# A change to a kernel

A Trainium2 kernel in Tile. Each change is traced through the code before it is run; then its result is given, and at the end why.

## The inputs

From the reference program:

~~~python
D_MODEL = 2048
BATCH = 1
SEQ = 256
DEPTH = 2
MIX_WIDTH = 2048
CONV_WIDTH = 1024
CONV_KERNEL = 31
MOBA_HEADS = 8
MOBA_HEAD_DIM = 128
MOBA_WIDTH = MOBA_HEADS * MOBA_HEAD_DIM
MOBA_BLOCK = 256
MOBA_TOPK = 3
MOBA_QCHUNK = 32
EVEN_IN = 3 * CONV_WIDTH + 4 * MOBA_WIDTH
DSA_HEADS = 16
DSA_HEAD_DIM = 128
DSA_WIDTH = DSA_HEADS * DSA_HEAD_DIM
Q_LORA = 512
KV_LORA = 256
IDX_HEADS = 16
IDX_DIM = 64
DSA_TOPK_MAX = 256
DSA_QCHUNK = 128
ODD_IN = Q_LORA + KV_LORA + IDX_DIM + IDX_HEADS + DSA_WIDTH
N_EVEN = (DEPTH + 1) // 2
N_ODD = DEPTH // 2
EPS = 1e-6
DEPTH_2 = 1
N_DN_HEADS = 8
DN_HEAD_DIM = 128
DN_WIDTH = N_DN_HEADS * DN_HEAD_DIM
N_FOURIER_GROUPS = 8
FOURIER_GROUP_DIM = 128
FOURIER_WIDTH = N_FOURIER_GROUPS * FOURIER_GROUP_DIM
CONV_WIDTH_2 = 5
CHUNK = 64
D_FF = 4 * D_MODEL
N_BRANCHES = 2
SPLIT_SIZES = (DN_WIDTH, DN_WIDTH, DN_WIDTH, DN_WIDTH, FOURIER_WIDTH, 4 * N_DN_HEADS, N_BRANCHES * D_MODEL)
IN_WIDTH = int(sum(SPLIT_SIZES))
def setup_inputs(seed=0):
    out = dict(first_inputs(seed))
    for name, value in second_inputs(seed + 1).items():
        if name != "x":
            out[name + "_2"] = value
    return out
def setup_inputs(seed=0):
    import zlib
    import numpy as np
    out = dict(_drawn_inputs(seed))
    spreads = {}
    factors = {'even_norm': 7.755,
     'even_b_glu': 8.0,
     'even_b_dw': 6.25,
     'even_conv_ln_g': 8.0,
     'even_conv_ln_b': 8.0,
     'even_b_pw': 7.255,
     'odd_norm': 4.294,
     'odd_q_norm': 5.846,
     'odd_kv_norm': 8.0,
     'odd_ik_ln_g': 5.805,
     'odd_ik_ln_b': 6.809,
     'g_mix_2': 4.341,
     'g_dn_head_2': 22.498,
     'g_mlp_2': 12.021,
     'g_final_2': 8.425}
    for name, (base, spread) in spreads.items():
        noise = np.random.default_rng([zlib.crc32(name.encode()), seed]).standard_normal(out[name].shape)
        drawn = base * np.exp(spread * noise) if base else spread * noise
        out[name] = jnp.asarray(drawn.astype(out[name].dtype))
    for name, factor in factors.items():
        out[name] = (out[name] * factor).astype(out[name].dtype)
    return out
~~~

## The kernel

This version passes the check below. Parts that the changes do not touch are left out, as marked.

~~~python
import math
from functools import partial
from contextlib import ExitStack
import numpy as np
import concourse.bass as bass
import concourse.tile as tile
from concourse import mybir
from concourse._compat import with_exitstack
F32 = mybir.dt.float32
F32R = mybir.dt.float32r
BF16 = mybir.dt.bfloat16
AF = mybir.ActivationFunctionType
ALU = mybir.AluOpType
AX = mybir.AxisListType
PSUM = bass.MemoryType.PSUM
P = 128
T = 256
D = 2048
EPS = 1e-6
EPS2 = 128 * EPS * EPS
NEG = -1e30
GONE = -3e38
RK, RB = 2, 5
WK, WB = 2, 3
PACE = 1.4
DB = 7
PACE2 = 0.57
Y1, Y2 = 8, 8
ORD = ((0, 1, 2, 3), (4, 5, 6, 7, 8, 9))
COLS = [
    ("even_norm", 16), ("b_glu", 16), ("b_dw", 8), ("ln_g", 8), ("ln_b", 8), ("b_pw", 8),
    ("odd_norm", 16), ("q_norm", 4), ("kv_norm", 2), ("ik_g", 1), ("ik_b", 1),
    ("final_norm", 16), ("g_mix", 16), ("g_mlp", 16), ("g_head", 1), ("w_dw", 248), ("conv_w", 120),
]
COL_AT = {}
_n = 0
for _k, _w in COLS:
    COL_AT[_k] = (_n, _w)
    _n += _w
NCOLS = _n
@with_exitstack
def body(ctx: ExitStack, tc: tile.TileContext, I, out, stop=None, dbg=None):
    nc = tc.nc
    cst = ctx.enter_context(tc.tile_pool(name="cst", bufs=1))
    wp = ctx.enter_context(tc.tile_pool(name="wp", bufs=3))
    act = ctx.enter_context(tc.tile_pool(name="act", bufs=4))
    tmp = ctx.enter_context(tc.tile_pool(name="tmp", bufs=2))
    pan = ctx.enter_context(tc.tile_pool(name="pan", bufs=2, space=PSUM))
    pms = ctx.enter_context(tc.tile_pool(name="pms", bufs=4, space=PSUM))
    g0 = cst.tile([P, 16], F32, name="g0")
    with tc.high_priority():
        nc.sync.dma_start(g0, I["cols"][:, 0:16])
    cols = cst.tile([P, NCOLS], F32, name="cols")
    nc.gpsimd.dma_start(cols, I["cols"])
    kons = cst.tile([P, 128 + 384], F32, name="kons")
    nc.gpsimd.dma_start(kons, I["kons"])
    ident = kons[:, 0:128]
    cmask = kons[:, 128:512]
    ones = cst.tile([P, P], F32, name="ones")
    nc.vector.memset(ones, 1.0)
    eps = cst.tile([P, 1], F32, name="eps")
    nc.vector.memset(eps, EPS)
    eps2 = cst.tile([P, 1], F32, name="eps2")
    nc.vector.memset(eps2, EPS2)
    def col(name, j, n=1):
        o, _ = COL_AT[name]
        return cols[:, o + j : o + j + n]
    blk = ExitStack()
    b1 = blk.enter_context(tc.tile_pool(name="b1", bufs=1))
    xres = b1.tile([P, 2, D], F32, name="xres")
    def ms(name, tag="ms"):
        return pms.tile([P, 512], F32, name=name, tag=tag, bufs=2)
    def mb(name):
        return ms(name, "mb")
    def ps_panel(name):
        return pan.tile([P, 2, 512], F32, name=name, tag="pan")
    aside, due = [], [0.0]
    def split_w(raw, nk, ncol, name):
        with tc.high_priority():
            hi = wp.tile([P, WK, 512], F32R, name=f"wh_{name}", tag="wh", bufs=WB)
            lo = wp.tile([P, WK, 512], F32R, name=f"wl_{name}", tag="wl", bufs=WB)
            h, l = hi[:, :nk, :ncol], lo[:, :nk, :ncol]
            nc.scalar.copy(h, raw)
            sub = nc.vector.tensor_sub(l, raw, h.bitcast(F32))
        if aside:
            with tc.issue_after(sub.ins):
                due[0] += PACE * nk
                while aside and due[0] >= 1:
                    due[0] -= 1
                    aside.pop(0)()
        if behind:
            with tc.issue_after(sub.ins):
                run_behind(PACE2 * nk)
        return h, l
    behind, paid = [], [0.0]
    def run_behind(us=None):
        paid[0] += us or 0
        while behind and (us is None or paid[0] > 0):
            try:
                paid[0] -= next(behind[0])
            except StopIteration:
                behind.pop(0)
        if not behind:
            paid[0] = 0.0
    def finish_aside():
        while aside:
            aside.pop(0)()
    uid = [0]
    here = [b1]
    def gemm(W, c0, ncol, kts, xs, mode, ps, before=None):
        n = len(kts)
        at = 0
        rk = 2 if before else RK
        for s in range(0, n, rk):
            grp = kts[s : s + rk]
            uid[0] += 1
            if before and s % 4 == 0:
                before(s // 4)
            with tc.high_priority():
                raw = wp.tile([P, RK, 512], F32, name=f"wr_{uid[0]}", tag="wr", bufs=RB)
                nc.sync.dma_start(
                    raw[:, : len(grp), :ncol],
                    W[grp[0] * P : (grp[-1] + 1) * P, c0 : c0 + ncol].rearrange(
                        "(k p) c -> p k c", p=P
                    ),
                )
            for u in range(0, len(grp), WK):
                sub = grp[u : u + WK]
                wh, wl = split_w(raw[:, u : u + len(sub), :ncol], len(sub), ncol, f"{uid[0]}_{u}")
                for k, kt in enumerate(sub):
                    xh, xl = xs(kt)
                    first, last = at == 0, at == n - 1
                    at += 1
                    if mode == "A":
                        for tt in range(2):
                            o = ps[:, tt, :ncol]
                            t0, t1 = tt * P, (tt + 1) * P
                            nc.tensor.matmul(o, xh[:, t0:t1], wh[:, k, :], start=first, stop=False)
                            nc.tensor.matmul(o, xh[:, t0:t1], wl[:, k, :], start=False, stop=False)
                            nc.tensor.matmul(o, xl[:, t0:t1], wh[:, k, :], start=False, stop=last)
                    else:
                        for j in range((ncol + P - 1) // P):
                            m = min(P, ncol - j * P)
                            o = ps[:m, j // 2, (j % 2) * T : (j % 2 + 1) * T]
                            c = slice(j * P, j * P + m)
                            st = first and j % 2 == 0
                            nc.tensor.matmul(o, wh[:, k, c], xh, start=st, stop=False, skip_group_check=True)
                            nc.tensor.matmul(o, wh[:, k, c], xl, start=False, stop=False, skip_group_check=True)
                            nc.tensor.matmul(o, wl[:, k, c], xh, start=False, stop=last, skip_group_check=True)
    def panel_pair(name, dt=F32R, tag="x"):
        h = act.tile([P, 4, T], dt, name=f"{name}h", tag=f"{tag}h")
        l = act.tile([P, 4, T], dt, name=f"{name}l", tag=f"{tag}l")
        return h, l
    def lookup(pairs):
        return lambda kt: (pairs[kt // 4][0][:, kt % 4, :], pairs[kt // 4][1][:, kt % 4, :])
    def split(hi, lo, src):
        nc.scalar.copy(hi, src)
        nc.vector.tensor_sub(lo, src, hi.bitcast(F32))
    def rsqrt_of(o, ss, n, add=EPS):
        uid[0] += 1
        w = ss.shape[1]
        pool = here[0] if w > 2 else tmp
        a = pool.tile([P, w], F32, name=f"rs_{uid[0]}", tag=f"rs{w}", bufs=1 if w > 2 else 2)
        nc.scalar.activation(o, ss, AF.Abs_reciprocal_sqrt, scale=1.0 / n, bias=eps if add == EPS else eps2)
        nc.vector.scalar_tensor_tensor(a, ss, n * add, o, ALU.add, ALU.mult)
        nc.vector.scalar_tensor_tensor(a, a, -0.5 / n, o, ALU.mult, ALU.mult)
        nc.vector.scalar_tensor_tensor(o, a, 1.5, o, ALU.add, ALU.mult)
    def row_bcast(r, name):
        rb = cst.tile([P, 512], F32, name=name, tag="rbc", bufs=2)
        ps = ms(f"{name}_ps")
        for tt in range(2):
            dg = tmp.tile([P, P], F32, name=f"{name}_dg{tt}", tag="dg")
            nc.vector.tensor_scalar(dg, ident, r[:, tt : tt + 1], None, op0=ALU.mult)
            nc.tensor.matmul(ps[:, tt * P : (tt + 1) * P], ones, dg, start=True, stop=True)
        nc.scalar.copy(rb[:, 0:T], ps[:, 0:T])
        nc.scalar.copy(rb[:, T : 2 * T], ps[:, 0:T])
        return rb
    def mul_rows(o, ps, rb):
        with tc.high_priority():
            nc.vector.tensor_tensor(
                o.rearrange("p (a b) t -> p a (b t)", a=2), ps, rb[:, None, :].to_broadcast([P, 2, 512]), op=ALU.mult
            )
# ... lines 183 to 199 left out
    def attend(name, qT, kT, v0, v1, bias, scale):
# ... lines 201 to 203 left out
        S = b1.tile([P, 384], F32, name=f"{name}_S", tag="att_s", bufs=2)
        nc.vector.tensor_add(S, s[:, 0:384], bias)
        m = b1.tile([P, 8], F32, name=f"{name}_m", tag="att_m", bufs=2)
        cut = (slice(0, 128), slice(128, 384))
        for tt in range(2):
            nc.vector.tensor_reduce(m[:, tt : tt + 1], S[:, cut[tt]], AX.X, ALU.max)
# ... lines 210 to 221 left out
        PT = b1.tile([P, 384], F32, name=f"{name}_PT", tag="att_p", bufs=2)
# ... lines 223 to 227 left out
    def out_proj(W, kts, xs, name, gain, res, old=None):
        old = old or (lambda tt, p: res[:, tt, p * 512 : (p + 1) * 512])
        ss = cst.tile([P, 2, 4], F32, name=f"{name}_ss", tag="ss", bufs=2)
        pairs = []
        for p in range(4):
            ps = ps_panel(f"{name}_{p}")
            gemm(W, p * 512, 512, kts, xs, "A", ps)
            c = slice(p * 512, (p + 1) * 512)
            for tt in range(2):
                nc.vector.tensor_add(res[:, tt, c], ps[:, tt, :], old(tt, p))
                sq = tmp.tile([P, 512], BF16, name=f"{name}_sq{p}{tt}", tag="sq")
                nc.scalar.activation(sq, res[:, tt, c], AF.Square, accum_out=ss[:, tt, p : p + 1])
            pr = panel_pair(f"{name}_x{p}")
            transposed_pair(pr, [res[:, 0, c], res[:, 1, c]], gain, 4 * p, 4)
            pairs.append(pr)
        return pairs, ss
    def rstd_of(ss, name, n=D):
        t = cst.tile([P, 2], F32, name=f"{name}_sum", tag="rsum", bufs=2)
        r = cst.tile([P, 2], F32, name=f"{name}_r", tag=f"{name}_r")
        nc.vector.tensor_reduce(t, ss, AX.X, ALU.add)
        rsqrt_of(r, t, n)
        return r
    def done(name, srcs):
        if stop == name:
            for o, s in srcs:
                nc.sync.dma_start(o, s)
            return True
        return False
    start = ExitStack()
    e0 = start.enter_context(tc.tile_pool(name="ev0", bufs=1))
    xp = []
    acc = e0.tile([P, 4, T], F32, name="sumsq")
    def load_x(p):
        raw = e0.tile([P, 4, T], F32, name=f"xraw{p}", tag="xraw", bufs=4)
        pr = panel_pair(f"x0_{p}")
        with tc.high_priority():
            nc.sync.dma_start(raw, I["xT"][:, 4 * p : 4 * p + 4, :])
            for j in range(4):
                g = g0[:, 4 * p + j : 4 * p + j + 1]
                nc.scalar.activation(pr[0][:, j, :], raw[:, j, :], AF.Copy, scale=g)
                nc.vector.scalar_tensor_tensor(
                    pr[1][:, j, :], raw[:, j, :], g, pr[0][:, j, :].bitcast(F32), ALU.mult, ALU.subtract
                )
        xp.append(pr)
        if p == 0:
            nc.scalar.activation(acc, raw, AF.Square)
        else:
            sq = e0.tile([P, 4, T], F32, name=f"xsq{p}", tag="xsq", bufs=2)
            nc.scalar.activation(sq, raw, AF.Square)
            nc.gpsimd.tensor_add(acc, acc, sq)
    K16 = list(range(16))
    xs = lookup(xp)
# ... lines 280 to 284 left out
    rb = cst.tile([P, 512], F32, name="ev_rb", tag="rbc", bufs=2)
    rsqrt_of(rb[:, 0:T], ps[:, 0:T], D)
    nc.scalar.copy(rb[:, T : 2 * T], rb[:, 0:T])
    rt = cst.tile([P, 2], F32, name="ev_rt")
# ... lines 289 to 294 left out
    with tc.tile_pool(name="ev", bufs=2) as ev:
        W = I["even_w_in"]
        u, cacc = [], []
        def tap(o, i, w):
            nc.vector.scalar_tensor_tensor(o, i, col("w_dw", w), o, ALU.mult, ALU.add)
        for p in range(2):
            ps = ps_a0 if p == 0 else ps_panel(f"aval{p}")
            if p:
                gemm(W, p * 512, 512, K16, xs, "B", ps)
            uv = ev.tile([P, 4, T], F32, name=f"u{p}", tag="u")
# ... lines 305 to 307 left out
            sg = ev.tile([P, 4, T], F32, name=f"sg{p}", tag="sg", bufs=1)
# ... lines 309 to 311 left out
            for j in range(4):
                nc.vector.scalar_tensor_tensor(
                    uv[:, j, :], uv[:, j, :], col("b_glu", 4 * p + j), sg[:, j, :], ALU.add, ALU.mult
                )
            u.append(uv)
            ca = ev.tile([P, 4, T], F32, name=f"ca{p}", tag="ca")
            for j in range(4):
# ... lines 319 to 322 left out
            for s in range(1, 31):
                for j in range(4):
                    aside.append(partial(tap, ca[:, j, s:], uv[:, j, : T - s], (4 * p + j) * 31 + 30 - s))
            cacc.append(ca)
        q, k, v, ag = [], [], [], []
        for lst, c0, nm in ((q, 3072, "q"), (k, 4096, "k")):
            for p in range(2):
                ps = ps_panel(f"e{nm}{p}")
                gemm(W, c0 + p * 512, 512, K16, xs, "B", ps)
                t = ev.tile([P, 4, T], F32, name=f"e{nm}_{p}", tag=f"e{nm}")
                mul_rows(t, ps, rb)
                lst.append(t)
        for p in range(2):
            ps = ps_panel(f"ev{p}")
            gemm(W, 5120 + p * 512, 512, K16, xs, "A", ps)
            t = ev.tile([P, 2, 512], F32, name=f"ev_{p}", tag="evv")
            for tt in range(2):
                nc.scalar.activation(t[:, tt, :], ps[:, tt, :], AF.Copy, scale=rt[:, tt : tt + 1])
            v.append(t)
        for tt in range(2):
            tc.keep_in_program_order(nc.sync.dma_start(xres[:, tt, :], I["x"][tt * P : (tt + 1) * P, :]))
# ... lines 344 to 350 left out
        for p in range(2):
            ps = ps_panel(f"agate{p}")
            gemm(W, 2048 + p * 512, 512, K16, xs, "B", ps)
            t = ev.tile([P, 4, T], F32, name=f"ag_{p}", tag="ag")
            mul_rows(t, ps, rb)
            nc.scalar.activation(t, t, AF.Silu)
            ag.append(t)
        finish_aside()
        cps = ms("ln_mu")
        for c in range(8):
            nc.tensor.matmul(cps[:, 0:T], ones, cacc[c // 4][:, c % 4, :], start=c == 0, stop=c == 7)
        mu = ev.tile([P, T], F32, name="ln_mu_sb", tag="mu", bufs=1)
# ... lines 363 to 370 left out
        rl = ev.tile([P, T], F32, name="ln_r", tag="mu", bufs=1)
        rsqrt_of(rl, vps[:, 0:T], 1024)
        cp = []
        for p in range(2):
# ... lines 375 to 380 left out
            ch = ev.tile([P, 4, T], F32R, name=f"ch{p}", tag="ek")
            cl = ev.tile([P, 4, T], F32R, name=f"cl{p}", tag="u")
            split(ch, cl, ca)
            cp.append((ch, cl))
        yp = [None] * 4
        for p in range(2):
            ps = ps_panel(f"bgate{p}")
            gemm(W, 6144 + p * 512, 512, K16, xs, "B", ps)
            t = ev.tile([P, 4, T], F32, name=f"bg_{p}", tag="sg", bufs=1)
# ... lines 390 to 392 left out
            yp[2 + p] = panel_pair(f"y0_{2 + p}", tag="y")
            split(*yp[2 + p], q[p])
        cs = lookup(cp)
        for p in range(2):
# ... lines 397 to 403 left out
            yp[p] = panel_pair(f"y0_{p}", tag="y")
            split(*yp[p], ag[p])
    xp, ss = out_proj(I["even_w_out"], K16[8:] + K16[:8], lookup(yp), "eo", lambda kt: col("odd_norm", kt), xres)
    if done("x1", [(out[tt * P : (tt + 1) * P, :], xres[:, tt, :]) for tt in range(2)]):
# ... lines 408 to 412 left out
    with tc.tile_pool(name="od", bufs=2) as od:
        W = I["odd_w_in"]
        ps = ps_panel("cq")
        gemm(W, 0, 512, K16, xs, "A", ps)
        st = od.tile([P, 24], F32, name="od_st", tag="st", bufs=1)
        def rms_scale(ps, c0, n, at):
            for tt in range(2):
                sq = tmp.tile([P, 512], BF16, name=f"lsq{at}{tt}", tag="sq")
                nc.scalar.activation(
                    sq[:, :n], ps[:, tt, c0 : c0 + n], AF.Square, scale=rt[:, tt : tt + 1],
                    accum_out=st[:, at + tt : at + tt + 1],
                )
            rsqrt_of(st[:, at + 2 : at + 4], st[:, at : at + 2], n)
            nc.vector.tensor_mul(st[:, at + 2 : at + 4], st[:, at + 2 : at + 4], rt)
            return st[:, at + 2 : at + 4]
        r = rms_scale(ps, 0, 512, 0)
        lat = od.tile([P, 2, 512], F32, name="cqn", tag="ok")
        for tt in range(2):
            nc.vector.tensor_scalar(lat[:, tt, :], ps[:, tt, :], r[:, tt : tt + 1], None, op0=ALU.mult)
        cqp = (od.tile([P, 4, T], F32R, name="cqh", tag="cqh", bufs=1),
               od.tile([P, 4, T], F32R, name="cql", tag="cql", bufs=1))
# ... lines 434 to 437 left out
        lat2 = od.tile([P, 2, 384], F32, name="ckvn", tag="ov")
        for tt in range(2):
            nc.vector.tensor_scalar(lat2[:, tt, 0:256], ps[:, tt, 0:256], r[:, tt : tt + 1], None, op0=ALU.mult)
        kvp = (od.tile([P, 2, T], F32R, name="kvh", tag="kvh", bufs=1),
               od.tile([P, 2, T], F32R, name="kvl", tag="kvl", bufs=1))
        iw = od.tile([P, 2, 16], F32, name="iw", tag="iw", bufs=1)
# ... lines 444 to 465 left out
        ikT = od.tile([P, T], F32, name="ikT", tag="ikT", bufs=1)
# ... lines 467 to 470 left out
        for p in range(2):
            ps = ps_panel(f"iq{p}")
            gemm(I["odd_w_iq"], p * 512, 512, [0, 1, 2, 3], cqs, "B", ps)
            t = od.tile([P, 4, T], F32, name=f"iq_{p}", tag="oq")
            nc.scalar.copy(t.rearrange("p (a b) t -> p a (b t)", a=2), ps)
            iq.append(t)
        sc = od.tile([P, 384], F32, name="sc", tag="sc", bufs=1)
        for h in range(16):
            t = iq[h // 8][:, (h % 8) // 2, :]
            b = (h % 2) * 64
            ps = (ms if h % 2 else mb)(f"ix{h}")
            nc.tensor.matmul(ps[:, 0:128], t[b : b + 64, 0:128], ikT[b : b + 64, 0:128], start=True, stop=True)
            nc.tensor.matmul(ps[:, 128:384], t[b : b + 64, 128:256], ikT[b : b + 64, :], start=True, stop=True)
            rl = b1.tile([P, 384], F32, name=f"rl{h}", tag="att_s", bufs=2)
            nc.scalar.activation(rl, ps[:, 0:384], AF.Relu)
            prev = cmask if h == 0 else sc
            for tt, c in ((0, slice(0, 128)), (1, slice(128, 384))):
                nc.vector.scalar_tensor_tensor(
                    sc[:, c], rl[:, c], iw[:, tt, h : h + 1], prev[:, c], ALU.mult, ALU.add
                )
        m8 = od.tile([P, 2, 8], F32, name="m8", tag="m8", bufs=1)
        for _ in range(8):
            for tt, c in ((0, slice(0, 128)), (1, slice(128, 384))):
                nc.vector.max(out=m8[:, tt, :], in_=sc[:, c])
                nc.vector.match_replace(out=sc[:, c], in_to_replace=m8[:, tt, :], in_values=sc[:, c], imm_value=GONE)
# ... lines 496 to 498 left out
        for p in range(4):
            ps = ps_panel(f"og{p}")
            gemm(W, 848 + p * 512, 512, K16, xs, "B", ps)
            t = od.tile([P, 4, T], F32, name=f"og_{p}", tag="sg", bufs=4)
            mul_rows(t, ps, rb)
            nc.scalar.activation(t, t, AF.Silu)
            sg.append(t)
        yp = []
        for p in range(4):
            ps = ps_panel(f"oq{p}")
            gemm(I["odd_w_qb"], p * 512, 512, [0, 1, 2, 3], cqs, "B", ps)
            q = od.tile([P, 4, T], F32, name=f"oq_{p}", tag="oq")
# ... lines 511 to 513 left out
            k = od.tile([P, 4, T], F32, name=f"ok_{p}", tag="ok")
# ... lines 515 to 517 left out
            v = od.tile([P, 2, 512], F32, name=f"ov_{p}", tag="ov")
            nc.scalar.copy(v, ps)
            pr = panel_pair(f"y1_{p}", tag="y")
            for j in range(4):
                o = attend(
# ... lines 523 to 525 left out
                nc.vector.tensor_mul(sg[p][:, j, :], o, sg[p][:, j, :])
                split(pr[0][:, j, :], pr[1][:, j, :], sg[p][:, j, :])
            yp.append(pr)
    mid = blk.enter_context(tc.tile_pool(name="mid", bufs=1))
    fnb = mid.tile([P, D], F32, name="fnb")
    nc.gpsimd.dma_start(fnb, I["final_norm"].partition_broadcast(P))
    fgm = cst.tile([P, 16], F32, name="fgm")
    nc.vector.tensor_mul(fgm, col("final_norm", 0, 16), col("g_mix", 0, 16))
# ... lines 534 to 537 left out
    dr = ctx.enter_context(tc.tile_pool(name="dr", bufs=1, space=bass.MemoryType.DRAM))
    x2d = dr.tile([P, 2, D], F32, name="x2d")
    rf = rstd_of(ss, "fin1")
    ss = cst.tile([P, 2, 4], F32, name="x2_ss", tag="ss", bufs=2)
    for p in range(4):
        c = slice(p * 512, (p + 1) * 512)
        for tt in range(2):
            nc.vector.scalar_tensor_tensor(xres[:, tt, c], xres[:, tt, c], rf[:, tt : tt + 1], fnb[:, c], ALU.mult, ALU.mult)
            sq = tmp.tile([P, 512], BF16, name=f"x2_sq{p}{tt}", tag="sq")
            nc.scalar.activation(sq, xres[:, tt, c], AF.Square, accum_out=ss[:, tt, p : p + 1])
        nc.gpsimd.dma_start(x2d[:, :, c], xres[:, :, c])
    r2 = rstd_of(ss, "mix")
    rt = cst.tile([P, 2], F32, name="b2_rt")
# ... lines 551 to 554 left out
    gated = dr.tile([8, P, 4, T], F32, name="gated")
    zd = dr.tile([2, P, 4, T], F32, name="zd")
    with tc.tile_pool(name="b2", bufs=1) as b2:
        here[0] = b2
        W = I["w_in_2"]
        k2 = b2.tile([P, 896], F32, name="k2")
        nc.gpsimd.dma_start(k2, I["kons2"][:, 0:896])
        tri = [k2[:, 0:384], k2[:, 384:768]]
        lv = [k2[:, 768:832], k2[:, 832:896]]
        k2r = b2.tile([P, 6, P], F32R, name="k2r")
        stage = b2.tile([P, 512], F32, name="k2_in", tag="ef", bufs=2)
        nc.gpsimd.dma_start(stage, I["kons2"][:, 896:1408])
        nc.scalar.copy(k2r[:, 0:4, :].rearrange("p a c -> p (a c)"), stage)
        nc.scalar.copy(k2r[:, 4, :], ones)
        nc.scalar.copy(k2r[:, 5, :], ident)
        strict, after = [k2r[:, 0, :], k2r[:, 1, :]], [k2r[:, 2, :], k2r[:, 3, :]]
        ones_r, ident_r = k2r[:, 4, :], k2r[:, 5, :]
        B, GS = 32, P * P + P
        scr = [dr.tile([16 * GS], F32, name=f"scr{i}") for i in range(3)]
        as_mats = lambda t: t.rearrange("(g e) -> g e", e=GS)[:, 0 : P * P].rearrange("g (p c) -> p g c", c=P)
        as_blocks = lambda t: t.rearrange("(n e) -> n e", e=GS // 4)[:, 0 : B * P].rearrange("n (j c) -> n j c", c=P)[:, :, 0:B]
        zero = b2.tile([P, 4, T], F32, name="zero", tag="pre", bufs=2).rearrange("p a t -> p (a t)")
        nc.gpsimd.memset(zero, 0.0)
        for t in scr[1:]:
            for c0 in range(0, 16 * GS // P, 688):
                nc.gpsimd.dma_start(t.rearrange("(p c) -> p c", p=P)[:, c0 : c0 + 688], zero[:, 0:688])
        adt = b2.tile([P, 32], F32, name="adt")
        nc.gpsimd.dma_start(adt, I["adt"].partition_broadcast(P))
        lnb = b2.tile([P, 2, 16], F32, name="lnb")
        dech = b2.tile([P, 2, 16], F32R, name="dech")
        decl = b2.tile([P, 2, 16], F32, name="decl")
        def ef(name, shape=(P, 512), dt=F32):
            return b2.tile(list(shape), dt, name=name, tag="ef", bufs=2)
        def de(name, shape=(P, 512)):
            return b2.tile(list(shape), F32, name=name, tag="de", bufs=4)
        def dslot(name, dt=F32):
            return b2.tile([P, 4, T], dt, name=name, tag="d", bufs=DB)
        def projected(c0, name):
            ps = ps_panel(name)
            gemm(W, c0, 512, K16, xs, "B", ps)
            pre = b2.tile([P, 4, T], F32, name=f"{name}_pre", tag="pre", bufs=2)
            mul_rows(pre, ps, rb)
            return pre
        def convolved(c0, ft0, name):
            pre = projected(c0, name)
            cv = dslot(f"{name}_cv")
            for j in range(4):
                nc.scalar.activation(cv[:, j, :], pre[:, j, :], AF.Copy, scale=col("conv_w", (ft0 + j) * 5 + 2))
            for s in (0, 1, 3, 4):
                o = s - 2
                a, b = max(0, -o), T - max(0, o)
                for j in range(4):
                    nc.vector.scalar_tensor_tensor(
                        cv[:, j, a:b], pre[:, j, a + o : b + o], col("conv_w", (ft0 + j) * 5 + s), cv[:, j, a:b],
                        ALU.mult, ALU.add,
                    )
            nc.scalar.activation(cv, cv, AF.Silu)
            return cv
        def decays():
# ... lines 614 to 621 left out
            w = b2.tile([P, 6, 2, 32], F32, name="soft")
# ... lines 623 to 636 left out
            ea = b2.tile([P, 16], F32, name="ealog")
# ... lines 638 to 640 left out
            )
            split(dech, decl, c[:, :, 0:16])
        def delta(hf, q, k, v):
            n = f"d{hf}"
            yt = lambda name, tag: act.tile([P, 4, T], F32, name=name, tag=tag)
# ... lines 646 to 655 left out
            kn = b2.tile([P, 4, 8], F32, name=f"{n}_kn", tag="kn", bufs=2)
# ... lines 657 to 665 left out
            V = dslot(f"{n}_V").rearrange("p a (b c) -> p (a b c)", b=2).rearrange("p (t f) -> p t f", t=2)
            for tt in range(2):
# ... lines 668 to 670 left out
                for h in range(4):
                    c = slice(h * P, (h + 1) * P)
                    nc.scalar.activation(V[:, tt, c], ps[:, c], AF.Copy, scale=w[:, 4 * tt + h : 4 * tt + h + 1])
                yield 1.0
            Rd = [b2.tile([P, 4, 384], F32, name=f"{n}_R{d}", tag="R", bufs=2) for d in range(2)]
            Aw = [b2.tile([P, 4, 384], F32, name=f"{n}_A{d}", tag="A", bufs=2) for d in range(2)]
            diag = [Rd[0][:, :, 128:384], Rd[1][:, :, 0:256]]
            diag = [t.rearrange("p h (u c) -> p h u c", u=2) for t in diag]
            off = [Rd[0][:, :, 0:128], Rd[1][:, :, 256:384]]
            cuts = ((slice(0, 256), slice(256, 384)), (slice(0, 128), slice(128, 384)))
            for h in range(4):
                G = de(f"{n}_G{h}")
                H = de(f"{n}_H{h}")
                for t, o in ((k, G), (q, H)):
# ... lines 685 to 690 left out
                    for jt in range(2):
                        c = slice(jt * T, (jt + 1) * T)
                        nc.scalar.activation(o[:, c], ps[:, c], AF.Copy, scale=s_[:, 4 * jt + h : 4 * jt + h + 1])
                    yield 0.6
                for d in range(2):
                    hd = d * 8 + 4 * hf + h
                    cut = cuts[d]
                    gm = []
                    for w in (dech.bitcast(F32), decl):
                        g = b2.tile([P, 384], F32R, name=f"{n}_gm{h}{d}{len(gm)}", tag="gm", bufs=3)
                        for tt in range(2):
                            nc.scalar.activation(g[:, cut[tt]], tri[d][:, cut[tt]], AF.Copy, scale=w[:, tt, hd : hd + 1])
                        gm.append(g)
                        yield 0.5
                    ps = mb(f"{n}_D{h}{d}")
                    far, at, dg = (
                        (slice(256, 384), slice(0, 128), slice(128, 384)) if d == 0
                        else (slice(0, 128), slice(256, 384), slice(0, 256))
                    )
                    for g in gm:
                        nc.tensor.matmul(ps[:, 0:384], strict[d], g, start=g is gm[0], stop=False, skip_group_check=True)
                    for g in gm:
                        nc.tensor.matmul(ps[:, at], ones_r, g[:, far], start=False, stop=False, skip_group_check=True)
                    nc.tensor.matmul(
# ... lines 715 to 717 left out
                    F = de(f"{n}_F{h}{d}", (P, 384))
                    for tt in range(2):
                        nc.scalar.activation(F[:, cut[tt]], ps[:, cut[tt]], AF.Exp, bias=lnb[:, tt, hd : hd + 1])
                    c = slice(d * P, d * P + 384)
                    nc.vector.tensor_mul(Rd[d][:, h, :], F, G[:, c])
                    nc.vector.tensor_mul(Aw[d][:, h, :], F, H[:, c])
                    yield 0.7
            o = dslot(f"{n}_o")
            nc.scalar.activation(o, q, AF.Square, scale=(P * EPS) ** 0.5)
            yield 1.0
            mats = [as_mats(t) for t in scr]
            for d in range(2):
                for u in range(2):
                    nc.gpsimd.dma_start(mats[0][:, d * 8 + u : (d + 1) * 8 : 2, :], diag[d][:, :, u, :])
            flat = lambda t: t.rearrange("p a t -> p (a t)")
            N, S, U = flat(yt(f"{n}_N", "yh")), flat(yt(f"{n}_S", "yl")), flat(yt(f"{n}_U", "yh"))
            sq3 = lambda t, a=0, b=64: t[a:b, :].rearrange("p (j i) -> p j i", j=B)
            nc.gpsimd.dma_start(sq3(N, 0, 32), as_blocks(scr[0])[0:32])
            nc.gpsimd.dma_start(sq3(U, 32, 64), as_blocks(scr[0])[32:64])
            nc.vector.tensor_copy(sq3(N, 32, 64), sq3(U, 32, 64).rearrange("p j i -> p i j"))
            nc.gpsimd.memset(S[0:64, :], 0.0)
            nc.gpsimd.memset(S[0:64, 0 : B * B : B + 1], 1.0)
            yield Y1
            N3, S3, U3 = sq3(N), sq3(S), sq3(U)
# ... lines 742 to 749 left out
            for t, lo, hi in ((scr[1], S, U), (scr[2], U, S)):
                nc.gpsimd.dma_start(as_blocks(t)[0:32], sq3(lo, 0, 32))
                nc.gpsimd.dma_start(as_blocks(t)[32:64], sq3(hi, 32, 64))
            yield 1.1
            X, Tr = [], []
            for d in range(2):
                for lst, m, tag in ((X, mats[1], "yh"), (Tr, mats[2], "yl")):
                    t = flat(yt(f"{n}_{tag}{d}", tag)).rearrange("p (g c) -> p g c", c=P)
                    nc.gpsimd.dma_start(t, m[:, d * 8 : (d + 1) * 8, :])
                    lst.append(t)
            yield Y2
            four = lambda t: t.rearrange("p (g c) -> p g c", c=P)
            eight = lambda t: t.rearrange("p (g c) -> p g c", c=64)
            pairs_ = lambda t: t.rearrange("p g (w x c) -> p g w x c", w=2, x=2)
            for d in range(2):
# ... lines 765 to 771 left out
                Z = flat(yt(f"{n}_Z{d}", "yl")).rearrange("p (g c) -> p g c", c=P)
                nc.gpsimd.memset(pairs_(Z)[:, :, :, 1 - x, :], 0.0)
                nc.vector.tensor_tensor(
                    pairs_(Z)[:, :, :, x, :], eight(zp).rearrange("p g (w c) -> p g w c", w=2),
# ... lines 776 to 779 left out
                for g in range(8):
                    nc.tensor.matmul(
                        eight(xp_)[:, g, :], Z[:, g, :], pairs_(X[d])[:, g, :, 1 - x, :], start=True, stop=True
                    )
                s, a0 = slice(64 * d, 64 * d + 64), (0, 96)[d]
                tp_ = mb(f"{n}_tz{d}")
                t8 = tp_[:, 0:256].rearrange("p (g c) -> p g c", c=32)
# ... lines 787 to 791 left out
                v4 = pairs_(X[d])[:, :, :, 1 - x, :]
                nc.vector.tensor_tensor(v4, v4, eight(xp_).rearrange("p g (w c) -> p g w c", w=2), op=ALU.subtract)
                yield 1.0
                r = slice(64 * (1 - d), 64 * (1 - d) + 64)
                zp = mb(f"{n}_z2{d}")
                for g in range(8):
                    nc.tensor.matmul(
                        eight(zp)[r, g, :], R8(g)[s, r], Tr[d][s, g, s], start=True, stop=True
                    )
                Z2 = flat(yt(f"{n}_Y{d}", "yl")).rearrange("p (g c) -> p g c", c=P)
                nc.scalar.copy(Z2[r, :, 0:64], eight(zp)[r])
                yield 0.5
                xp_ = mb(f"{n}_x2{d}")
                for g in range(8):
                    nc.tensor.matmul(
                        eight(xp_)[s, g, :], Z2[r, g, 0:64], X[d][r, g, r], start=True, stop=True
                    )
                nc.vector.tensor_tensor(X[d][s, :, r], X[d][s, :, r], eight(xp_)[s], op=ALU.subtract)
                yield 0.6
            Ws = []
            for d in range(2):
                ws = [None, None]
                for step in range(2):
                    tt = step if d == 0 else 1 - step
                    src = V[:, tt, :]
                    if step:
                        yp_ = mb(f"{n}_y{d}")
                        for h in range(4):
                            nc.tensor.matmul(
                                four(yp_)[:, h, :], off[d][:, h, :], four(ws[1 - tt])[:, h, :], start=True, stop=True
                            )
                        src = ef(f"{n}_v{d}")
                        nc.vector.tensor_tensor(src, V[:, tt, :], yp_, op=ALU.subtract)
                        yield 0.6
                    wp_ = mb(f"{n}_w{d}{tt}")
                    for h in range(4):
                        nc.tensor.matmul(
                            four(wp_)[:, h, :], X[d][:, 2 * h + tt, :], src[:, h * P : (h + 1) * P], start=True, stop=True
                        )
                    ws[tt] = de(f"{n}_W{d}{tt}")
                    nc.scalar.copy(ws[tt], wp_)
                    yield 0.5
                Ws.append(ws)
            for a in range(2):
                ps = mb(f"{n}_O{a}")
                for e in range(2):
                    h = 2 * a + e
                    oc = ps[:, e * T : (e + 1) * T]
                    o0, o1 = oc[:, 0:128], oc[:, 128:256]
                    jobs = (
                        (0, 0, o1, Aw[0][:, h, 0:128]),
                        (0, 0, o0, Aw[0][:, h, 128:256]),
                        (0, 1, o1, Aw[0][:, h, 256:384]),
                        (1, 0, o0, Aw[1][:, h, 0:128]),
                        (1, 1, o1, Aw[1][:, h, 128:256]),
                        (1, 1, o0, Aw[1][:, h, 256:384]),
                    )
                    for i, (d, tt, dst, rhs) in enumerate(jobs):
                        nc.tensor.matmul(
                            dst, Ws[d][tt][:, h * P : (h + 1) * P], rhs, start=e == 0 and i == 0, stop=i == 5,
                            skip_group_check=True,
                        )
                sq = ef(f"{n}_osq{a}")
                nc.scalar.activation(sq, ps, AF.Square, scale=P ** -0.5)
                yield 0.6
                sp = mb(f"{n}_oss{a}")
                nc.tensor.matmul(sp, ones, sq, start=True, stop=False)
                nc.tensor.matmul(
                    sp, ones, o[:, 2 * a : 2 * a + 2, :].rearrange("p a t -> p (a t)"), start=False, stop=True
                )
                r = ef(f"{n}_or{a}")
                rsqrt_of(r, sp, 1, EPS2)
                nc.vector.scalar_tensor_tensor(
                    o[:, 2 * a : 2 * a + 2, :].rearrange("p a t -> p (a t)"), ps, col("g_head", 0), r, ALU.mult, ALU.mult
                )
                yield 2.6
            os_.append(o)
        def gate(p):
            g = projected(5152 + p * 512, f"g{p}")
            nc.scalar.activation(g, g, AF.Sigmoid)
            nc.gpsimd.dma_start(gated[p], g)
        def zgate(p):
            z = projected(3072 + p * 512, f"z{p}")
            nc.scalar.activation(z, z, AF.Silu)
            nc.gpsimd.dma_start(zd[p], z)
        os_ = []
        for hf in range(2):
            q = convolved(hf * 512, 4 * hf, f"q{hf}")
            k = convolved(1024 + hf * 512, 8 + 4 * hf, f"k{hf}")
            v = convolved(2048 + hf * 512, 16 + 4 * hf, f"v{hf}")
            if hf == 0:
                decays()
            behind.append(delta(hf, q, k, v))
            for p in ORD[hf]:
                (gate if p < 8 else lambda p: zgate(p - 8))(p)
        run_behind()
        dft = []
        for nm, tag, b, c in (("t", "A", 2, slice(0, 1024)), ("d", "gm", 3, slice(1024, 1280))):
            n = c.stop - c.start
            src = b2.tile([P, n], F32, name=f"dft_{nm}", tag="pre", bufs=2)
            nc.gpsimd.dma_start(src, I["dft"][:, c])
            pr = [b2.tile([P, n], F32R, name=f"dft_{nm}{i}", tag=tag, bufs=b) for i in range(2)]
            split(*pr, src)
            dft.append(pr)
        def thrice(o, a, b, start, stop):
            nc.tensor.matmul(o, a[0], b[0], start=start, stop=False)
            nc.tensor.matmul(o, a[0], b[1], start=False, stop=False)
            nc.tensor.matmul(o, a[1], b[0], start=False, stop=stop)
        def fourier(p, f):
            pr = (dslot(f"fr{p}h", F32R), dslot(f"fr{p}l", F32R))
            for g in range(4):
                xc = ms(f"xc{p}{g}")
                X2 = [ef(f"X2{p}{g}{i}", dt=F32R) for i in range(2)]
                for tt in range(2):
                    c = slice(tt * T, (tt + 1) * T)
                    thrice(xc[:, c], [t[:, g, tt * P : (tt + 1) * P] for t in f], dft[1], True, True)
                    r = rt[:, tt : tt + 1]
                    nc.scalar.activation(X2[0][:, c], xc[:, c], AF.Copy, scale=r)
                    nc.vector.scalar_tensor_tensor(X2[1][:, c], xc[:, c], r, X2[0][:, c].bitcast(F32), ALU.mult, ALU.subtract)
                fo = mb(f"fo{p}{g}")
                for i in range(4):
                    c = slice(i * P, (i + 1) * P)
                    thrice(
                        fo[:, 0:T], [t[:, c] for t in X2], [t[:, i * T : (i + 1) * T] for t in dft[0]], i == 0, i == 3
                    )
                split(pr[0][:, g, :], pr[1][:, g, :], fo[:, 0:T])
            frp.append(pr)
        fs, frp, opp = [], [], []
        for p in range(2):
            ps = ps_panel(f"f{p}")
            gemm(W, 4096 + p * 512, 512, K16, xs, "B", ps)
            f = [b2.tile([P, 4, T], F32R, name=f"f{p}_{i}", tag=("R", "pre")[p], bufs=2) for i in range(2)]
            a, b = (t.rearrange("p (a b) t -> p a (b t)", a=2) for t in f)
            split(a, b, ps)
            fs.append(f)
        fourier(0, fs[0])
        for p in range(2):
            z = act.tile([P, 4, T], F32, name=f"z{p}_back", tag="yh")
            nc.sync.dma_start(z, zd[p])
            nc.vector.tensor_mul(os_[p], os_[p], z)
            pr = panel_pair(f"op{p}")
            split(*pr, os_[p])
            opp.append(pr)
        yp = []
        for p in range(4):
            t = []
            for i, (w, pairs, nm) in enumerate((("w_dn_up_2", opp, "a"), ("w_fourier_2", frp, "f"))):
                ps = ps_panel(f"y{nm}{p}")
                gemm(I[w], p * 512, 512, list(range(8)), lookup(pairs), "B", ps)
                if (p, i) == (0, 0):
                    fourier(1, fs[1])
                g = b2.tile([P, 4, T], F32, name=f"gb{nm}{p}", tag="pre", bufs=2)
                nc.sync.dma_start(g, gated[4 * i + p])
                nc.vector.tensor_tensor(
                    g.rearrange("p (a b) t -> p a (b t)", a=2), ps, g.rearrange("p (a b) t -> p a (b t)", a=2), op=ALU.mult
                )
                t.append(g)
            nc.vector.tensor_add(t[0], t[0], t[1])
            pr = panel_pair(f"y2_{p}", tag="y")
            split(*pr, t[0])
            yp.append(pr)
        if stop == "mix":
            return
    mp = ctx.enter_context(tc.tile_pool(name="mp", bufs=1))
    xres = mp.tile([P, 2, D], F32, name="xres2")
    def old_x(tt, p):
        if tt == 0:
            old_x.t = mp.tile([P, 2, 512], F32, name=f"x2_{p}", tag="x2", bufs=2)
            nc.sync.dma_start(old_x.t, x2d[:, :, p * 512 : (p + 1) * 512])
        return old_x.t[:, tt, :]
    xp, ss = out_proj(I["w_o_2"], K16, lookup(yp), "wo", lambda kt: col("g_mlp", kt), xres, old_x)
    if done("x3", [(out[tt * P : (tt + 1) * P, :], xres[:, tt, :]) for tt in range(2)]):
        return
    xs = lookup(xp)
    rm = rstd_of(ss, "mlp")
    rm2 = cst.tile([P, 2], F32, name="rm2")
    nc.vector.tensor_mul(rm2, rm, rm)
    def up(g, p):
        n = f"u{g}{p}"
        ps = ps_panel(n)
        gemm(I["w_mlp_up_2"], (4 * g + p) * 512, 512, K16, xs, "B", ps)
        r = mp.tile([P, 4, T], F32, name=f"{n}_r", tag="relu", bufs=2)
        nc.scalar.activation(r.rearrange("p (a b) t -> p a (b t)", a=2), ps, AF.Relu)
        nc.vector.tensor_mul(r, r, r)
        if g % 2 == 0:
            pr = panel_pair(n, tag="y")
        else:
            pr = (mp.tile([P, 4, T], F32R, name=f"{n}h", tag="hh", bufs=4),
                  mp.tile([P, 4, T], F32R, name=f"{n}l", tag="hl", bufs=4))
        split(*pr, r)
        return pr
    fs = cst.tile([P, 2, 4], F32, name="fs", tag="ss", bufs=2)
    def down(g, p, hs):
        ps = ps_panel(f"dn{g}{p}")
        base = 16 * g
        gemm(I["w_mlp_down_2"], p * 512, 512, [base + i for i in range(16)], lambda kt: hs(kt - base), "A", ps)
        c = slice(p * 512, (p + 1) * 512)
        for tt in range(2):
            nc.vector.scalar_tensor_tensor(
                xres[:, tt, c], ps[:, tt, :], rm2[:, tt : tt + 1], xres[:, tt, c], ALU.mult, ALU.add
            )
            if g == 3:
                sq = tmp.tile([P, 512], BF16, name=f"fsq{p}{tt}", tag="sq")
                nc.scalar.activation(sq, xres[:, tt, c], AF.Square, accum_out=fs[:, tt, p : p + 1])
    cur = [up(0, p) for p in range(4)]
    for g in range(4):
        nxt = []
        for p in range(4):
            if g < 3:
                nxt.append(up(g + 1, p))
            down(g, p, lookup(cur))
        cur = nxt
    r = rstd_of(fs, "last")
    for p in range(4):
        c = slice(p * 512, (p + 1) * 512)
        gb = mp.tile([P, 512], F32, name=f"gf_bc{p}", tag="gf", bufs=4)
        nc.gpsimd.dma_start(gb, I["g_final"][c].partition_broadcast(P))
        for tt in range(2):
            nc.vector.scalar_tensor_tensor(xres[:, tt, c], xres[:, tt, c], r[:, tt : tt + 1], gb, ALU.mult, ALU.mult)
            nc.sync.dma_start(out[tt * P : (tt + 1) * P, c], xres[:, tt, c])
def _consts():
    ident = np.eye(P)
    i = np.arange(P)[:, None]
    j = np.arange(256)[None, :]
    m0 = np.where(j[:, :128] <= i, 0.0, NEG)
    m1 = np.where(j <= i + 128, 0.0, NEG)
    kons = np.concatenate([ident, m0, m1], axis=1)
    c = np.arange(P)[None, :]
    iu, il, one = (i <= c) * 1.0, (i >= c) * 1.0, np.ones((P, P))
    half = np.arange(64)[None, :] // 32 * 2
    l0, l1 = (i // 32 == half + 1) * 1.0, (i // 32 == half) * 1.0
# ... lines 1023 to 1031 left out
    angd = 2 * np.pi * (np.outer(d, d) % P) / P
    dft = np.concatenate([ct[0], st[0], ct[1], st[1], np.cos(angd), np.sin(angd)], axis=1)
    return {k: np.ascontiguousarray(v, dtype=np.float32) for k, v in (("kons", kons), ("kons2", kons2), ("dft", dft))}
def layouts(inp):
    a = {k: np.asarray(v) for k, v in inp.items()}
# ... lines 1037 to 1063 left out
def kernel(**inputs):
# ... lines 1065 to 1068 left out
    aps = {
        k: nc.dram_tensor(f"in_{k}", v.shape, mybir.dt.from_np(v.dtype), kind="ExternalInput").ap()
        for k, v in arrays.items()
    }
    out = nc.dram_tensor("out_0", (1, T, D), F32, kind="ExternalOutput").ap()
# ... lines 1074 to 1078 left out
~~~

## The check

Each version is built for the chip and then run in the instruction-level simulator with its race detector on. The run must end, and the outputs must be finite and agree with the reference within bounds. A version can fail by a data race, a semaphore race, a deadlock, NaN or inf, wrong values, a read of memory that it has not written, or a refusal by the build. The simulator fills memory that was never written with NaN and refuses most reads of bytes that still belong to an earlier tile. Tile gives a tile its slot at its first write; tiles of one tag take their slots in the order in which the code first writes them, while other ready work may be reordered; a deadlock over slots is found when the kernel is built.

## Change 1, to the kernel above

~~~diff
--- before.py
+++ after.py
@@ -24,7 +24,7 @@
 WK, WB = 2, 3
 PACE = 1.4
 DB = 7
-PACE2 = 0.57
+PACE2 = 0.6
 Y1, Y2 = 8, 8
 ORD = ((0, 1, 2, 3), (4, 5, 6, 7, 8, 9))
 COLS = [
@@ -884,15 +884,6 @@
             behind.append(delta(hf, q, k, v))
             for p in ORD[hf]:
                 (gate if p < 8 else lambda p: zgate(p - 8))(p)
-        run_behind()
-        dft = []
-        for nm, tag, b, c in (("t", "A", 2, slice(0, 1024)), ("d", "gm", 3, slice(1024, 1280))):
-            n = c.stop - c.start
-            src = b2.tile([P, n], F32, name=f"dft_{nm}", tag="pre", bufs=2)
-            nc.gpsimd.dma_start(src, I["dft"][:, c])
-            pr = [b2.tile([P, n], F32R, name=f"dft_{nm}{i}", tag=tag, bufs=b) for i in range(2)]
-            split(*pr, src)
-            dft.append(pr)
         def thrice(o, a, b, start, stop):
             nc.tensor.matmul(o, a[0], b[0], start=start, stop=False)
             nc.tensor.matmul(o, a[0], b[1], start=False, stop=False)
@@ -924,6 +915,15 @@
             a, b = (t.rearrange("p (a b) t -> p a (b t)", a=2) for t in f)
             split(a, b, ps)
             fs.append(f)
+        run_behind()
+        dft = []
+        for nm, tag, b, c in (("t", "A", 2, slice(0, 1024)), ("d", "gm", 3, slice(1024, 1280))):
+            n = c.stop - c.start
+            src = b2.tile([P, n], F32, name=f"dft_{nm}", tag="pre", bufs=2)
+            nc.gpsimd.dma_start(src, I["dft"][:, c])
+            pr = [b2.tile([P, n], F32R, name=f"dft_{nm}{i}", tag=tag, bufs=b) for i in range(2)]
+            split(*pr, src)
+            dft.append(pr)
         fourier(0, fs[0])
         for p in range(2):
             z = act.tile([P, 4, T], F32, name=f"z{p}_back", tag="yh")
~~~

### Trace

1. The diff, hunk by hunk.
 - Hunk 1: `PACE2 = 0.57` becomes 0.6. It scales `run_behind(PACE2 * nk)` in `split_w`, so it alters how early the pieces of `delta` are traced.
 - Hunk 2: `run_behind()` and the `dft` block leave their place after the `hf` loop. The block uses tag "pre" for `src` (bufs 2), "A" (bufs 2) for the `t` pair and "gm" (bufs 3) for the `d` pair.
 - Hunk 3: the same lines are placed after the `for p in range(2)` loop that fills `fs`, before `fourier(0, fs[0])`. That loop uses the two `pan` slots, "R" (bufs 2) for `f0_0`, `f0_1`, and "pre" (bufs 2) for `f1_0`, `f1_1`.

2. The pace. Each 512-column gemm over K16 pays 16 * 0.6 = 9.6 instead of 9.12. For `hf=1` the six ORD entries pay 57.6, and the gemm of `f0` pays 9.6 more, 67.2 before the first write of `f0_0`. The printed yields of `delta` give V 2.0; four heads at 1.2 + 3.4 = 18.4; then 1.0, Y1 8, 1.1, Y2 8; the doubling stages 2 * 2.1 = 4.2; Ws 3.2; the outputs 6.4. The sum is 52.3, plus the yields in left-out lines 742 to 749 and elsewhere. For `hf=0`, four gates and three convolved panels pay 7 * 9.6 = 67.2 as well. A different pace changes only where the generator is resumed; tile names and reads inside it keep their order.

3. Does "R" break? `f0_0` and `f0_1` take the two slots last held by `d1_R0` and `d1_R1`. Their last readers include `off[d][:, h, :]` in the Ws stage. If the generator is past that at 67.2, the slots free normally. If it is not, the remaining readers are traced in the gemm of `f1` under `tc.issue_after(sub.ins)`, which orders them behind weight splits. Those splits need only "wr", "wh" and "wl" slots, not `f0`, so the readers can be scheduled while the copy into `f0_0` waits. The unseen yields prevent an exact position, but no cycle appears from the printed lines here.

4. Do the `pan` slots close? `f0` holds one and `f1` the other, and `split(a, b, ps)` drains each. `delta` uses `mb` and the "ms" tag of `pms`, not `pan`, in the printed lines. This adds no dependence back onto `f0`.

5. Tags "A" and "gm" at the new place. `run_behind()` with `us=None` drains the generator before the `dft` pairs are first written, so `d1_A*` and the last `gm` tiles already have all their readers traced. The order inside these two tags is as before; `fourier` is first called after `dft` is filled. Names `dft` and `thrice` are looked up at call time, so the definition of `fourier` above the block is sound.

6. Tag "pre", slot by slot. The tag has two slots of 4,096 bytes per partition. After the last `zgate`, both preceding tiles have their final reader, `nc.gpsimd.dma_start(zd[p], z)`. In the new order the first writes are:
 - `f1_0`, written by `nc.scalar.copy(hi, src)`, takes the first slot.
 - `f1_1`, written by `nc.vector.tensor_sub(lo, ...)`, takes the second.
 - `dft_t`, written by `nc.gpsimd.dma_start(src, I["dft"][:, c])`, needs a third.

 So `dft_t` must wait for `f1_0` to be released.

7. Who releases `f1_0`? Its only reader is `fourier(1, fs[1])`, called in the `yp` loop at `(p, i) == (0, 0)`, through `thrice(xc[:, c], [t[:, g, ...] for t in f], dft[1], True, True)`. The release depends on every one of these matmuls that reads `f1_0`. They read `dft[1]`, which comes from `split(*pr, src)` on `dft_d`. `dft_d` is also a "pre" tile and follows `dft_t` in the tag. Thus `dft_t` waits for the release of `f1_0`; that waits for matmuls of `fourier(1)`; those wait for `dft[1]`, whose `src` comes behind `dft_t`. The cycle is closed.

8. Can reordering open it? First writes within a tag follow code order, so `dft_t` cannot overtake `f1_0`. In the earlier order `dft_t` and `dft_d` came first, and their `split` released both slots before `f1` asked for them. The later `gb` tiles sit behind `fourier(1)` in the code and offer no third slot.

9. Weighing. The pace change and the "R" slots show no fault in the printed lines. The "pre" cycle depends on two slots, two live `f1` tiles and the later `dft` sources, all printed, so it holds on every schedule. The forecast is a slot deadlock, expected to be reported while the kernel is built.

Verdict before the run: it deadlocks (chance of passing: 2 in 100).

### Result

The version deadlocked.

~~~text
DeadlockException: Deadlock detected!
Tile dft_t_13879 (needed by I-13880, InstDMACopy from kernel.py::923) is waiting for a slot of tag 'pre' of pool 'b2' (bufs=2); all of that tag's slots are held by f1_0_13875, f1_1_13876.
Tile wh_443_0_14350 (needed by I-14352, InstTensorCopy from kernel.py::83) is waiting for a slot of tag 'wh' of pool 'wp' (bufs=3); all of that tag's slots are held by wh_440_0_14260, wh_441_0_14290, wh_442_0_14320.
Tile wr_448_14511 (needed by I-14512, InstDMACopy from kernel.py::121) is waiting for a slot of tag 'wr' of pool 'wp' (bufs=5); all of that tag's slots are held by wr_443_14348, wr_444_14387, wr_445_14417, wr_446_14447, wr_447_14477.
If the tiles on a line above must be live at the same time, raise bufs= for their tag or give some of them another tag.
  line 1074, in kernel: with tile.TileContext(nc) as tc:
~~~

## Trying a fix

Steps 6 and 7 found this fault. The message's `dft_t_13879` waits for tag 'pre' (bufs=2), held by `f1_0_13875` and `f1_1_13876`; the 'wh' and 'wr' waits likely follow from it. Hunk 3's order needs `src` outside "pre"; tag "d" has equal slots, free after `run_behind()`.

~~~diff
--- before.py
+++ after.py
@@ -920,5 +920,5 @@
         for nm, tag, b, c in (("t", "A", 2, slice(0, 1024)), ("d", "gm", 3, slice(1024, 1280))):
             n = c.stop - c.start
-            src = b2.tile([P, n], F32, name=f"dft_{nm}", tag="pre", bufs=2)
+            src = b2.tile([P, n], F32, name=f"dft_{nm}", tag="d", bufs=DB)
             nc.gpsimd.dma_start(src, I["dft"][:, c])
             pr = [b2.tile([P, n], F32R, name=f"dft_{nm}{i}", tag=tag, bufs=b) for i in range(2)]
~~~

After `run_behind()` only the two `o` tiles in `os_` stay live in tag "d", so five of its seven slots come free. Both `src` tiles leave once `split` has read them, before `fr1h` and `fr1l` are needed; `fr0` and `fr1` plus the `o` tiles make six. No space is added. The remaining risk is a fault hidden by the first one, such as the pace with tag "R", but the message shows no wait on "R". Chance of passing: 88 in 100.

The patched version passed the check.

The run confirms that moving both `src` tiles to tag "d" clears the deadlock, and with `f0` still in "R" it shows no fault there at `PACE2 = 0.6`; it was not run on a chip. The patch cures the fault for the check. All three hunks of the change stay and no space is added. The try says that hunk 3's order "needs `src` outside "pre"". That is too strict: the message also allows more `bufs` for the tag or another tag for other tiles, such as the `f1` pair. The patch left the tags 'wh' and 'wr' as they were, and their waits went too, so they followed from the wait on 'pre'.

## Why change 1 failed

The deciding rule, that tiles of one tag are first written in code order, comes from the stated check. A wait for a slot can therefore never end when all of the tag's slots are held by tiles whose releases need the waiting tile itself or a later tile of its tag. In the passing kernel both `dft` sources were written and split before the `f1` pair asked for "pre", so their slots came free without `fourier(1, fs[1])`.

On a chip. The build stops while the instructions are being ordered, so no program exists and nothing reaches a chip.

The trace in hindsight. Steps 6 and 7 decided it, and the cycle that they trace is the one that the build found. The sum of printed yields, 52.3, and the 67.2 paid both recount correctly.

Step 7 is false in "Its only reader is `fourier(1, fs[1])`": `nc.vector.tensor_sub(lo, src, hi.bitcast(F32))` in `split` also reads `f1_0`. The last reader is still in `fourier(1)`, so the cycle stands.

Step 3 is false where it says that `tc.issue_after(sub.ins)` orders the remaining readers behind the weight splits. The edge goes only to instructions on the engine of `sub`, the Vector engine, and the reader that the step names, `off[d][:, h, :]`, is in a matmul on the Tensor engine. Readers that the gemm of `f1` does not reach are traced by the moved `run_behind()`, outside `issue_after`. Neither point adds a dependence on `f0`.

Step 4 is false in "the "ms" tag of `pms`": every printed PSUM tile of `delta` comes from `mb`, which passes tag "mb".

Steps 2, 3 and 4 leaned on left-out lines of `delta`. The patched version keeps `f0` in "R" and passed, which settles the doubt of step 3 for this pace.

To carry over. When a block that writes tiles of a shared tag is moved below other tiles of that tag, count the slots at its first write and check whether the releases of the tiles holding them need anything that the block produces. If a tile is given another tag instead, repeat the count there.
